# A change to a kernel

A Trainium2 kernel in Tile for eight cores. Each change is traced through the code before it is run; then its result is given, and at the end why.

## The inputs

From the reference program:

~~~python
D_MODEL = 1024
BATCH = 1
SEQ = 2048
DEPTH = 2
CHUNK = 64
N_MIXERS = 2
N_ATTN_LAYERS = (DEPTH + 1) // 2
N_RNN_LAYERS = DEPTH // 2
ATTN_HEADS = 16
ATTN_HEAD_DIM = D_MODEL // ATTN_HEADS
ATTN_WIDTH = ATTN_HEADS * ATTN_HEAD_DIM
Q_BLOCK = 128
RNN_WIDTH = D_MODEL
RNN_BLOCK_WIDTH = 256
RNN_BLOCKS = RNN_WIDTH // RNN_BLOCK_WIDTH
CONV_WIDTH = 4
LRU_C = 8.0
DEEPNORM_ALPHA = (2.0 * DEPTH) ** 0.25
DEEPNORM_BETA = (8.0 * DEPTH) ** -0.25
LN_EPS = 1e-5
kernel_name = "fox_rglru_deepnorm_hybrid"
_drawn_inputs = setup_float32
def setup_float32(seed: int = 0) -> dict:
    key = jax.random.key(0)
    ks = jax.random.split(key, 16)
    nA, nR = N_ATTN_LAYERS, N_RNN_LAYERS
    f32 = jnp.float32
    x = jax.random.normal(ks[0], (BATCH, SEQ, D_MODEL), f32)
    ln_g = 1.0 + 0.02 * jax.random.normal(ks[1], (DEPTH, D_MODEL), f32)
    ln_b = 0.02 * jax.random.normal(ks[2], (DEPTH, D_MODEL), f32)
    attn_w_in = jax.random.normal(ks[3], (nA, D_MODEL, 4 * ATTN_WIDTH + ATTN_HEADS), f32) * D_MODEL ** -0.5
    attn_b_f = jax.random.uniform(ks[4], (nA, ATTN_HEADS), f32, 1.0, 4.0)
    attn_w_out = jax.random.normal(ks[5], (nA, ATTN_WIDTH, D_MODEL), f32) * (ATTN_WIDTH ** -0.5 * DEEPNORM_BETA)
    rnn_w_in = jax.random.normal(ks[6], (nR, D_MODEL, 2 * RNN_WIDTH), f32) * D_MODEL ** -0.5
    rnn_conv_w = jax.random.normal(ks[7], (nR, CONV_WIDTH, RNN_WIDTH), f32) * CONV_WIDTH ** -0.5
    rnn_conv_b = 0.02 * jax.random.normal(ks[8], (nR, RNN_WIDTH), f32)
    rnn_w_a = jax.random.normal(ks[9], (nR, RNN_BLOCKS, RNN_BLOCK_WIDTH, RNN_BLOCK_WIDTH), f32) * RNN_BLOCK_WIDTH ** -0.5
    rnn_b_a = 0.02 * jax.random.normal(ks[10], (nR, RNN_WIDTH), f32)
    rnn_w_i = jax.random.normal(ks[11], (nR, RNN_BLOCKS, RNN_BLOCK_WIDTH, RNN_BLOCK_WIDTH), f32) * RNN_BLOCK_WIDTH ** -0.5
    rnn_b_i = 0.02 * jax.random.normal(ks[12], (nR, RNN_WIDTH), f32)
    a0 = jax.random.uniform(ks[13], (nR, RNN_WIDTH), f32, 0.9, 0.999)
    rnn_lambda = jnp.log(a0) - jnp.log1p(-a0)
    rnn_w_out = jax.random.normal(ks[14], (nR, RNN_WIDTH, D_MODEL), f32) * (RNN_WIDTH ** -0.5 * DEEPNORM_BETA)
    return {
        "x": x, "ln_g": ln_g, "ln_b": ln_b,
        "attn_w_in": attn_w_in, "attn_b_f": attn_b_f, "attn_w_out": attn_w_out,
        "rnn_w_in": rnn_w_in, "rnn_conv_w": rnn_conv_w, "rnn_conv_b": rnn_conv_b,
        "rnn_w_a": rnn_w_a, "rnn_b_a": rnn_b_a, "rnn_w_i": rnn_w_i, "rnn_b_i": rnn_b_i,
        "rnn_lambda": rnn_lambda, "rnn_w_out": rnn_w_out,
    }
def setup_float32(seed=0):
    import zlib
    import numpy as np
    out = dict(_drawn_inputs(seed))
    spreads = {}
    factors = {'rnn_conv_b': 5.87, 'rnn_b_a': 64.0, 'rnn_b_i': 55.859}
    for name, (base, spread) in spreads.items():
        noise = np.random.default_rng([zlib.crc32(name.encode()), seed]).standard_normal(out[name].shape)
        drawn = base * np.exp(spread * noise) if base else spread * noise
        out[name] = __import__('jax').numpy.asarray(drawn.astype(out[name].dtype))
    for name, factor in factors.items():
        out[name] = (out[name] * factor).astype(out[name].dtype)
    return out
def setup_inputs():
    return {k: jnp.asarray(v).astype(jnp.bfloat16) for k, v in setup_float32(0).items()}
~~~

## The kernel

This version passes the check below. Parts that the changes do not touch are left out, as marked.

~~~python
# ... lines 1 to 3 stand in the diff
ALU = mybir.AluOpType
AX = mybir.AxisListType
F32 = mybir.dt.float32
BF = mybir.dt.bfloat16
GROUPS = [list(range(8))]
# ... lines 9 to 14 stand in the diff
    nc = tc.nc
    pid = nc.partition_id()
    x = ins["x"][0]
    w_in = ins["attn_w_in"][0]
    out = outs[0][0]
    P = 128
    with (
        tc.sbuf_pool(name="const", bufs=1) as cp,
        tc.sbuf_pool(name="work", bufs=1) as wp,
        tc.sbuf_pool(name="pt", bufs=4) as ptp,
        tc.psum_pool(name="ps_s", bufs=3) as ps_s,
        tc.psum_pool(name="ps_o", bufs=2) as ps_o,
        tc.psum_pool(name="ps_m", bufs=3) as ps_m,
    ):
        blk, half = (pid & 6) >> 1, pid & 1
# ... lines 30 to 32 left out
        for q in range(2):
            (nc.sync, nc.scalar)[q].dma_start(
                out=xo2[q * 64:(q + 1) * 64], in_=xv[q, bass.ds(pid, 1)].rearrange("o s h d -> (o s) h d"))
        wqk = cp.tile([P, 2, 8, P], BF, name="wqk")
        wvg = cp.tile([P, 8, 258], BF, name="wvg")
        for c in range(2):
            (nc.sync, nc.scalar)[c].dma_start(
                out=wvg[:, :, c * P:(c + 1) * P],
                in_=w_in[:, bass.ds(pid * P + (c + 2) * 1024, P)].rearrange("(k p) e -> p k e", p=P))
        nc.scalar.dma_start(out=wvg[:, :, 256:258],
                            in_=w_in[:, bass.ds(pid * 2 + 4096, 2)].rearrange("(k p) e -> p k e", p=P))
        bfb = cp.tile([P, 2], BF, name="bfb")
        nc.scalar.dma_start(out=bfb[:], in_=ins["attn_b_f"][0:1, bass.ds(pid * 2, 2)].partition_broadcast(P))
        ident = cp.tile([P, P], BF, name="ident")
        nc.gpsimd.memset(ident[:], 0.0)
        nc.gpsimd.affine_select(out=ident[:], in_=ident[:], pattern=[[-1, P]], compare_op=ALU.not_equal,
                                fill=1.0, base=0, channel_multiplier=1)
        xto = wp.tile([P, 4, 8, 64], BF, name="xto", tag="xd")
        order = tc.manual_schedule(engines={mybir.EngineType.PE, mybir.EngineType.Pool})
        order.__enter__()
        for h in range(2):
            tp = ps_m.tile([P, 8, P], BF, name="tp", tag="m")
            for k in range(8):
                nc.tensor.transpose(tp[:, k, :], xo[h][:, k * P:(k + 1) * P], ident[:])
            for q in range(2):
                nc.vector.tensor_copy(out=xto[:, 2 * h + q], in_=tp[:, :, q * 64:(q + 1) * 64])
        xtb = [cp.tile([P, 2, 8, 512], BF, name=f"xt{p}") for p in range(2)]
# ... lines 60 to 122 stand in the diff
            d = eng.dma_start(out=out, in_=in_)
            tc.add_manual_dep(d.ins, sent[after].ins.name,
                              mybir.DependencyInfo(mybir.DependencyClass.Sync, mybir.DependencyReason.DATA),
# ... lines 126 to 131 stand in the diff
        wi = cp.tile([P, 2, 256], BF, name="wi")
        wo2 = cp.tile([P, 8, 1024], BF, name="wo2")
        gb = cp.tile([P, 4, 1024], BF, name="gb")
        wo1v = ins["attn_w_out"][0].rearrange("(k p) e -> p k e", p=P)
        wo2v = ins["rnn_w_out"][0].rearrange("(k p) e -> p k e", p=P)
        for i in range(4):
            later(wo1[:, i * 2:(i + 1) * 2], wo1v[:, i * 2:(i + 1) * 2])
        for i in range(2):
            later(wr[:, :, i * 256:(i + 1) * 256],
                  ins["rnn_w_in"][0, :, bass.ds(blk * 256 + i * 1024, 256)].rearrange("(k p) e -> p k e", p=P))
        for t, name in ((wa, "rnn_w_a"), (wi, "rnn_w_i")):
            later(t[:], ins[name][0, bass.ds(blk, 1)].rearrange("n (k p) d -> p (n k) d", p=P))
        for l in range(2):
            later(gb[:, 2 * l], ins["ln_g"][l:l + 1, :].partition_broadcast(P))
# ... lines 146 to 151 stand in the diff
        mxc = cp.tile([P, 2, 4], F32, name="mxc")
        zs, lss = [None] * 4, [None] * 4
        def project(c):
            s0 = c * 512
            z = zs[c] = wp.tile([P, 4, 2], F32, name=f"z{c}")
            for t in range(4):
                st = c * 4 + t
                pp = ps_m.tile([P, 512], F32, name="pp", tag="m")
                for k in range(8):
                    nc.tensor.matmul(pp[:, 0:258], lhsT=xt[c][:, k, t * P:(t + 1) * P], rhs=wvg[:, k],
                                     start=k == 0, stop=k == 7)
                nc.vector.tensor_copy(out=vaug[:, st, :, 0:64], in_=pp[:, 0:128].rearrange("p (h d) -> p h d", h=2))
                nc.scalar.copy(out=gate[:, st], in_=pp[:, 128:256])
                nc.vector.tensor_tensor(z[:, t], pp[:, 256:258], bfb[:], ALU.add)
                if t == 3:
                    az = wp.tile([P, 4, 2], F32, name="az")
                    nc.scalar.activation(az[:], z[:], ACT.Abs)
                    nc.scalar.activation(az[:], az[:], ACT.Exp, scale=-1.0)
                    nc.scalar.activation(az[:], az[:], ACT.Ln, bias=1.0)
                    ls = lss[c] = wp.tile([P, 4, 2], F32, name=f"ls{c}")
                    nc.vector.scalar_tensor_tensor(ls[:], z[:], 0.0, az[:], ALU.min, ALU.subtract)
# ... lines 173 to 175 left out
                    nc.vector.tensor_tensor(lo, ls[:], hi, ALU.subtract)
                yield
            for i, dst in ((0, qh), (1, kh)):
                pp = ps_m.tile([P, 512], F32, name="pp", tag="m")
                for k in range(8):
                    nc.tensor.matmul(pp[:], lhsT=wqk[:, i, k], rhs=xt[c][:, k], start=k == 0, stop=k == 7)
                sc = 0.125 if i == 0 else 1.0
                nc.vector.tensor_scalar(dst[0][0:64, s0:s0 + 512], pp[0:64, :], sc, None, ALU.mult)
                nc.scalar.mul(dst[1][64:128, s0:s0 + 512], pp[64:128, :], sc)
                yield
            gsl = gate[:, c * 4:(c + 1) * 4].rearrange("p a b -> p (a b)")
            th = wp.tile([P, 512], F32, name="th")
            nc.scalar.activation(th[:], gsl, ACT.Exp, scale=-1.0)
# ... lines 189 to 201 stand in the diff
                    nc.tensor.matmul(nps[:, i, t], lhsT=sq[:, i, t * P:(t + 1) * P], rhs=blk2[:],
                                     start=i + t == 0, stop=i == 1 and t == 3, skip_group_check=True)
            nc.vector.tensor_reduce(mxc[:, :, c], nps[:].rearrange("p a b c -> p a (b c)"), AX.X, ALU.max)
        def cumulate(c):
            ls, hi, lo = lss[c], lspp[:, 0, c * 4:(c + 1) * 4], lspp[:, 1, c * 4:(c + 1) * 4]
            if c < 3:
                nc.vector.tensor_reduce(run[c + 1][:], ls[:].rearrange("p a b -> p b a"), AX.X, ALU.add)
                if c > 0:
                    nc.vector.tensor_tensor(run[c + 1][:], run[c + 1][:], run[c][:], ALU.add)
                nc.vector.tensor_copy(out=runp[:, c + 1, 0], in_=run[c + 1][:])
                nc.vector.tensor_tensor(runp[:, c + 1, 1], run[c + 1][:], runp[:, c + 1, 0], ALU.subtract)
            cps = ps_m.tile([P, 4, 2], F32, name="cps", tag="m")
            cflat = cps[:].rearrange("p a b -> p (a b)")
            mms = [(cflat, ut, hi.rearrange("p a b -> p (a b)")), (cflat, ut, lo.rearrange("p a b -> p (a b)"))]
            for t in range(4):
                for i in range(2):
                    for u in range(t):
                        mms.append((cps[:, t], ones, lspp[:, i, c * 4 + u]))
                    if c > 0:
                        mms.append((cps[:, t], ones, runp[:, c, i]))
            for i, (o, l, r) in enumerate(mms):
                nc.tensor.matmul(o, lhsT=l[:], rhs=r, start=i == 0, stop=i == len(mms) - 1, skip_group_check=True)
            cum = wp.tile([P, 4, 2], F32, name="cum")
            nc.vector.tensor_copy(out=cum[:], in_=cps[:])
            r1 = wp.tile([P, 4, 2], F32, name="r1")
            cview = csrc[:].rearrange("p t (h b j) -> p t h b j", h=2, b=2)
            for piece in range(3):
                src = cum if piece == 0 else r1
                for h in range(2):
                    nc.vector.tensor_copy(out=cview[:, :, 1 - h, :, piece],
                                          in_=src[:, :, h].unsqueeze(2).to_broadcast([P, 4, 2]))
                if piece < 2:
                    for h in range(2):
                        nc.vector.tensor_tensor(r1[:, :, h], src[:, :, h], cview[:, :, 1 - h, 0, piece], ALU.subtract)
        def cum_rows(c):
            s0 = c * 512
            ctp = ps_m.tile([P, 4, P], BF, name="ctp", tag="m")
            for t in range(4):
                nc.tensor.transpose(ctp[:, t], csrc[:, t], ident[:])
            cf = ctp[:].rearrange("p a b -> p (a b)")
            for h in range(2):
# ... lines 243 to 249 stand in the diff
                i0 = max(0, j - 4 * c)
                q0, w = c * 512 + i0 * P, 512 - i0 * P
                s = ps_s.tile([P, 512], F32, name="s", tag="s")
                nc.tensor.matmul(s[:, 0:w], lhsT=kh[h][:, j * P:(j + 1) * P], rhs=qh[h][:, q0:q0 + w],
                                 start=True, stop=True)
                pt = ptp.tile([P, 512], BF, name="pt", tag="pt")
                nc.scalar.activation(pt[:, 0:w], s[:, 0:w], ACT.Exp)
                if j >= 4 * c:
                    nc.gpsimd.affine_select(out=pt[:, 0:P], in_=pt[:, 0:P], pattern=[[1, P]], compare_op=ALU.is_ge,
                                            fill=0.0, base=0, channel_multiplier=-1)
                pts[j] = pt, i0
            n = 0
            for j in range(2):
                weights(j)
            for j in range(nj):
                if j + 2 < nj:
                    weights(j + 2)
                pt, i0 = pts.pop(j)
                for i in range(i0, 4):
                    nc.tensor.matmul(po[:, i], lhsT=pt[:, (i - i0) * P:(i - i0 + 1) * P], rhs=vaug[:, j, h],
                                     start=n == 0, stop=j == nj - 1 and i == 3, skip_group_check=True)
                    n += 1
                yield
# ... lines 273 to 300 stand in the diff
            m = wp.tile([P, 4], F32, name="m")
            def scores(kc):
                s = ps_s.tile([P, 512], F32, name="s", tag="s")
                nc.tensor.matmul(s[:, 0:wid[kc]], lhsT=qh[h][:, qt * P:(qt + 1) * P],
                                 rhs=kh[h][:, kc * 512:kc * 512 + wid[kc]], start=True, stop=True)
                return s
            for kc in range(nch):
                s, w = scores(kc), wid[kc]
                if kc == nch - 1:
                    sm = wp.tile([P, 512], F32, name="th")
                    nc.vector.tensor_copy(out=sm[:, 0:w], in_=s[:, 0:w])
                    nc.gpsimd.affine_select(out=sm[:, w - P:w], in_=sm[:, w - P:w], pattern=[[-1, P]],
                                            compare_op=ALU.is_ge, fill=-3e38, base=0, channel_multiplier=1)
                    s = sm
                nc.vector.tensor_reduce(m[:, kc:kc + 1], s[:, 0:w], AX.X, ALU.max)
            nm = wp.tile([P, 1], F32, name="nm")
            nc.vector.tensor_reduce(nm[:], m[:, 0:nch], AX.X, ALU.max)
            nc.vector.tensor_scalar(nm[:], nm[:], -1.0, None, ALU.mult)
            po = ps_o.tile([P, 4, 65], F32, name="po", tag="o")
            for kc in range(nch):
                s, w = scores(kc), wid[kc]
                pq = ptp.tile([P, 512], BF, name="pt", tag="pt")
                nc.scalar.activation(pq[:, 0:w], s[:, 0:w], ACT.Exp, bias=nm[:])
                if kc == nch - 1:
                    nc.gpsimd.affine_select(out=pq[:, w - P:w], in_=pq[:, w - P:w], pattern=[[-1, P]],
                                            compare_op=ALU.is_ge, fill=0.0, base=0, channel_multiplier=1)
                tpq = ps_m.tile([P, 4, P], BF, name="tpq", tag="m")
                for i in range(w // P):
                    nc.tensor.transpose(tpq[:, i], pq[:, i * P:(i + 1) * P], ident[:])
                pqt = ptp.tile([P, 4, P], BF, name="pt", tag="pt")
                nc.vector.tensor_copy(out=pqt[:, 0:w // P], in_=tpq[:, 0:w // P])
                for i in range(w // P):
                    nc.tensor.matmul(po[:, 0], lhsT=pqt[:, i], rhs=vaug[:, kc * 4 + i, h],
                                     start=kc + i == 0, stop=kc * 4 + i == qt)
            rd = wp.tile([P, 1], F32, name="rdm")
            nc.vector.reciprocal(rd[:], po[:, 0, 64:65])
            nc.vector.scalar_tensor_tensor(og[:, qt, h * 64:(h + 1) * 64], po[:, 0, 0:64], rd[:],
                                           gate[:, qt, h * 64:(h + 1) * 64], ALU.mult, ALU.mult)
# ... lines 339 to 351 left out
        def exchange_o(g):
            pool, tag = ((ps_m, "m"), (ps_o, "o"))[g]
            ogt = wp.tile([P, 8, 2, 64], BF, name=f"ogt{g}")
            tp = pool.tile([P, 8, P], BF, name="tp", tag=tag)
            for r in range(8):
                nc.tensor.transpose(tp[:, r], og[:, g * 8 + r], ident[:])
            for q in range(2):
                nc.vector.tensor_copy(out=ogt[:, :, q],
                                      in_=tp[:, q * 4:(q + 1) * 4].rearrange("p a (b s) -> p (a b) s", s=64))
            gather(g, og_all[g][:].rearrange("p r c -> p (r c)"), ogt[:].rearrange("p r q s -> p (r q s)"),
                   ("rearrange", "R p (S c) -> S p (R c)"))
        def norm_stats(t, g):
            st = wp.tile([P, 2, 6], F32, name=f"st{g}")
            for i in range(2):
                nc.vector.bn_stats(st[:, i], t[:, i * 512:(i + 1) * 512])
            mv = wp.tile([P, 2], F32, name=f"mv{g}")
            nc.vector.bn_aggr(mv[:], st[:])
            rs = wp.tile([P, 1], F32, name=f"rs{g}")
            nc.vector.tensor_scalar(rs[:], mv[:, 1:2], EPS, None, ALU.add)
            nc.gpsimd.tensor_tensor(rs[:], rs[:], nhalf[:], ALU.pow)
            return mv, rs
        def layer2(g):
            pool, tag = ((ps_m, "m"), (ps_s, "s"))[g]
            def bank(name, shape=(P, 512), dt=F32):
                return pool.tile(list(shape), dt, name=name, tag=tag)
            if g == 0:
                fA, fB, fC, fD = (wp.tile([P, 2, 512], F32, name=f"f{i}")[:] for i in range(4))
            else:
                fA, fB, fC, fD = (t[:].bitcast(F32).rearrange("p (c s) -> p c s", c=2) for t in (*qh, *kh))
            t1 = wp.tile([P, 1024], F32, name=f"t1{g}", tag=f"t{g}")
            for i in range(2):
                ph = bank("ph")
                for k in range(8):
                    nc.tensor.matmul(ph[:], lhsT=og_all[g][:, k], rhs=wo1[:, k, i * 512:(i + 1) * 512],
                                     start=k == 0, stop=k == 7)
                    if k % 2 and i + k < 8:
                        yield
# ... lines 389 to 415 stand in the diff
            gs = wp.tile([P, 2, 512], BF, name=f"gs{g}")
            def inproj(ct):
                pu = bank("pu")
                for k in range(8):
                    nc.tensor.matmul(pu[:], lhsT=wr[:, k, ct * P:(ct + 1) * P], rhs=x1r[g][:, :, k],
                                     start=k == 0, stop=k == 7)
                    if k % 2:
                        yield
                return pu
            for ct in range(2):
                pu = yield from inproj(ct)
                nc.vector.tensor_copy(out=ut3[:, ct], in_=pu[:, 509:512])
                nc.scalar.copy(out=u[:, ct, 3:], in_=pu[:])
            yield
            gather(g, halo[:, 8 + 8 * g:16 + 8 * g], ut3[:].rearrange("p c t -> p (c t)"),
                   ("repeat", "R p c -> S p R c"))
            yield
            for ct in range(2):
                pg = yield from inproj(2 + ct)
                th = wp.tile([P, 512], BF, name=f"th{g}")
                nc.scalar.activation(th[:], pg[:], ACT.Tanh, scale=0.5)
                nc.vector.scalar_tensor_tensor(gs[:, ct], th[:], 1.0, pg[:], ALU.add, ALU.mult)
            yield
            nc.vector.tensor_copy(out=u[:, :, 0:3],
                                  in_=halo[:, bass.ds(pid + half * 6 + (8 * g + 1), 1), :].rearrange("p o (c t) -> p (o c) t", t=3))
            uc = wp.tile([P, 2, 512], BF, name=f"uc{g}")
            for ct in range(2):
                pc = bank("pc")
                for t in range(4):
                    nc.tensor.matmul(pc[:], lhsT=diag[:, 2 * t + ct], rhs=u[:, ct, t:t + 512], start=t == 0, stop=t == 3)
                if ct:
                    nc.scalar.activation(uc[:, ct], pc[:], ACT.Identity, bias=cb[:, ct:ct + 1])
# ... lines 448 to 453 stand in the diff
                    pr = bank("pr")
# ... lines 455 to 462 stand in the diff
                for dst, f, i in ((tl, ACT.Tanh, 1), (a2, ACT.Exp, 2), (a, ACT.Exp, 0)):
                    c1 = sp4[:, i, ct:ct + 1]
# ... lines 465 to 472 stand in the diff
            nc.vector.scalar_tensor_tensor(bt, ti[:], 1.0, uc[:], ALU.add, ALU.mult)
            hl = fA
            for ct in range(2):
                nc.vector.tensor_tensor(bt[:, ct], bt[:, ct], a2[:, ct], ALU.mult)
                nc.vector.tensor_tensor_scan(hl[:, ct], a[:, ct], bt[:, ct], 0.0, ALU.mult, ALU.add)
            nc.vector.tensor_copy(out=myend[:, 1], in_=hl[:, :, 511])
            yield
            gather(g, ends[g][:].rearrange("p r a c -> p r (a c)"), myend[:].rearrange("p a c -> p (a c)"),
                   ("repeat", "R p c -> S p R c"))
            ev = ends[g][:].rearrange("p (n q) a c -> p n q a c", q=2)
            for q in range(2):
                s0 = 4 + 8 * g + 4 * q
                nc.vector.tensor_tensor(full[:, s0:s0 + 4], ev[:, :, q, 0], full[:, s0 - 4:s0], ALU.mult)
                nc.vector.tensor_tensor(full[:, s0:s0 + 4], full[:, s0:s0 + 4], ev[:, :, q, 1], ALU.add)
            cin = wp.tile([P, 2], F32, name=f"cin{g}")
            nc.vector.tensor_copy(out=cin[:], in_=full[:, bass.ds(half * 4 + blk + 8 * g, 1), :].rearrange("p o c -> p (o c)"))
            y = wp.tile([P, 8, 2, 64], BF, name=f"y{g}", tag=f"xh{g}")
            for ct in range(2):
                nc.vector.tensor_tensor_scan(hl[:, ct], a[:, ct], bt[:, ct], cin[:, ct:ct + 1], ALU.mult, ALU.add)
                nc.vector.scalar_tensor_tensor(y[:, :, ct], hl[:, ct].rearrange("p (r s) -> p r s", s=64), 0.5,
                                               gs[:, ct].rearrange("p (r s) -> p r s", s=64), ALU.mult, ALU.mult)
            yield
            ya = wp.tile([P, 2, 8, 64], BF, name=f"ya{g}", tag=f"u{g}")
            gather(g, ya[:].rearrange("p c r s -> p c (r s)"), y[:].rearrange("p r c s -> p r (c s)"),
                   ("rearrange", "R p S (c s) -> S p c (R s)"), sizes={"c": 2})
            yield
            t2 = wp.tile([P, 1024], F32, name=f"t2{g}", tag=f"t{g}")
            for i in range(2):
                ph = bank("ph")
                for k in range(8):
                    nc.tensor.matmul(ph[:], lhsT=ya[:, k % 2, k // 2 * 2:k // 2 * 2 + 2].rearrange("p a b -> p (a b)"),
                                     rhs=wo2[:, k, i * 512:(i + 1) * 512], start=k == 0, stop=k == 7)
                    if k % 2 and i + k < 8:
                        yield
                nc.vector.scalar_tensor_tensor(t2[:, i * 512:(i + 1) * 512], x1[:, i * 512:(i + 1) * 512], ALPHA,
                                               ph[:], ALU.mult, ALU.add)
            mv, rs = norm_stats(t2, g)
            nc.vector.scalar_tensor_tensor(t2[:], t2[:], mv[:, 0:1], gb[:, 2], ALU.subtract, ALU.mult)
            ob = wp.tile([P, 1024], BF, name=f"ob{g}", tag=f"ti{g}")
            nc.vector.scalar_tensor_tensor(ob[:], t2[:], rs[:], gb[:, 3], ALU.mult, ALU.add)
# ... lines 513 to 516 left out
                                  in_=every[g][q * 64:(q + 1) * 64])
        def go(gen, n=1000):
            for _ in range(n):
                if next(gen, "end") == "end":
                    return
        def both(*parts):
            left = [n for _, n in parts]
            total = max(left)
            for step in range(total):
                for i, (gen, n) in enumerate(parts):
                    want = (step + 1) * n // total
# ... lines 528 to 600 stand in the diff
~~~

## The check

Each version is built for the chip and then run in the instruction-level simulator with its race detector on. The run must end, and the outputs must be finite and agree with the reference within bounds. A version can fail by a data race, a semaphore race, a deadlock, NaN or inf, wrong values, a read of memory that it has not written, or a refusal by the build. The simulator fills memory that was never written with NaN and refuses most reads of bytes that still belong to an earlier tile. Tile gives a tile its slot at its first write; tiles of one tag take their slots in the order in which the code first writes them, while other ready work may be reordered; a deadlock over slots is found when the kernel is built.

## Change 1, to the kernel above

~~~diff
--- before.py
+++ after.py
@@ -1,3 +1,4 @@
+import struct
 import concourse.bass as bass
 from concourse import mybir
 ACT = mybir.ActivationFunctionType
@@ -9,6 +10,8 @@
 ALPHA = 4.0 ** 0.25
 EPS = 1e-5
 SAFE = 4900.0
+PAIR1 = struct.unpack("<f", struct.pack("<I", 0x3F803F80))[0]
+PAIRM1 = struct.unpack("<f", struct.pack("<I", 0xBF80BF80))[0]
 def input_shard_spec():
     return {}
 def kernel(tc, ins, outs):
@@ -60,63 +63,40 @@
         xt = [xtb[p // 2][:, p % 2] for p in range(4)]
         with tc.collective(replica_groups=GROUPS, shared_outs=[t[:] for t in xtb], sems=4, stream="x") as cc:
             sent = []
-            for p in range(4):
+            def send_x(p):
                 cc.remote_dma_broadcast_einops(xt[p], xto[:, p], remote_sem=cc.sems[p],
                                                repeat="R p k s -> S p k (R s)")
                 sent.append(cc.last_trigger)
+            send_x(0)
+            send_x(1)
+            ones = cp.tile([P, P], BF, name="ones")
+            nc.gpsimd.memset(ones[:], 1.0)
+            ut = cp.tile([P, P], BF, name="ut")
+            nc.gpsimd.affine_select(out=ut[:], in_=ones[:], pattern=[[1, P]], compare_op=ALU.is_ge,
+                                    fill=0.0, base=0, channel_multiplier=-1)
+            blk2 = cp.tile([P, 2], BF, name="blk2")
+            nc.gpsimd.memset(blk2[:], 0.0)
+            for h in range(2):
+                nc.gpsimd.memset(blk2[h * 64:(h + 1) * 64, h:h + 1], 1.0)
+            qh = [cp.tile([P, 2048], BF, name=f"qh{h}") for h in range(2)]
+            kh = [cp.tile([P, 2048], BF, name=f"kh{h}") for h in range(2)]
+            for h in range(2):
+                b = 64 * (1 - h)
+                q2, k2 = qh[h][:].bitcast(F32), kh[h][:].bitcast(F32)
+                nc.gpsimd.memset(q2[b:b + 64], 0.0)
+                nc.gpsimd.memset(k2[b:b + 64], 0.0)
+                nc.gpsimd.memset(k2[b:b + 3], PAIR1)
+                nc.gpsimd.memset(q2[b + 32:b + 35], PAIRM1)
+            vaug = cp.tile([P, 16, 2, 65], BF, name="vaug")
+            nc.gpsimd.memset(vaug[:, :, :, 64:65], 1.0)
+            gate = cp.tile([P, 16, P], BF, name="gate")
+            og = cp.tile([P, 16, P], BF, name="og")
+            csrc = cp.tile([P, 4, P], BF, name="csrc")
+            nc.gpsimd.memset(csrc[:], 0.0)
+            send_x(2)
+            send_x(3)
             for p in range(4):
                 cc.wait_inc(cc.sems[p], 16, acquire=[xt[p]])
-        ones = cp.tile([P, P], BF, name="ones")
-        nc.gpsimd.memset(ones[:], 1.0)
-        ut = cp.tile([P, P], BF, name="ut")
-        nc.gpsimd.affine_select(out=ut[:], in_=ones[:], pattern=[[1, P]], compare_op=ALU.is_ge,
-                                fill=0.0, base=0, channel_multiplier=-1)
-        blk2 = cp.tile([P, 2], BF, name="blk2")
-        nc.gpsimd.memset(blk2[:], 0.0)
-        for h in range(2):
-            nc.gpsimd.memset(blk2[h * 64:(h + 1) * 64, h:h + 1], 1.0)
-        qh = [cp.tile([P, 2048], BF, name=f"qh{h}") for h in range(2)]
-        kh = [cp.tile([P, 2048], BF, name=f"kh{h}") for h in range(2)]
-        for h in range(2):
-            b = 64 * (1 - h)
-            nc.gpsimd.memset(qh[h][b:b + 64, :], 0.0)
-            nc.vector.memset(kh[h][b:b + 64, :], 0.0)
-            nc.vector.memset(kh[h][b:b + 3, :], 1.0)
-            nc.gpsimd.memset(qh[h][b + 32:b + 35, :], -1.0)
-        vaug = cp.tile([P, 16, 2, 65], BF, name="vaug")
-        nc.gpsimd.memset(vaug[:, :, :, 64:65], 1.0)
-        gate = cp.tile([P, 16, P], BF, name="gate")
-        og = cp.tile([P, 16, P], BF, name="og")
-        csrc = cp.tile([P, 4, P], BF, name="csrc")
-        nc.gpsimd.memset(csrc[:], 0.0)
-        vrows = cp.tile([32, P], BF, name="vrows")
-        for i, name in enumerate(("rnn_conv_b", "rnn_b_a", "rnn_b_i", "rnn_lambda")):
-            nc.sync.dma_start(out=vrows[i * 2:(i + 1) * 2, :],
-                              in_=ins[name][0, bass.ds(blk * 256, 256)].rearrange("(c p) -> c p", p=P))
-        for t in range(4):
-            nc.sync.dma_start(out=vrows[8 + 2 * t:10 + 2 * t, :],
-                              in_=ins["rnn_conv_w"][0, t, bass.ds(blk * 256, 256)].rearrange("(c p) -> c p", p=P))
-        for i, name in enumerate(("ln_g", "ln_b")):
-            nc.sync.dma_start(out=vrows[16 + i * 8:24 + i * 8, :], in_=ins[name][0].rearrange("(c p) -> c p", p=P))
-        pvp = ps_m.tile([P, 32], BF, name="pvp", tag="m")
-        nc.tensor.transpose(pvp[:], vrows[:], ident[0:32, 0:32])
-        pv = cp.tile([P, 32], F32, name="pv")
-        nc.vector.tensor_copy(out=pv[:], in_=pvp[:])
-        cb, cw, g1, b1 = pv[:, 0:2], pv[:, 8:16], pv[:, 16:24], pv[:, 24:32]
-        hb = cp.tile([P, 4], F32, name="hb")
-        nc.vector.tensor_scalar(hb[:], pv[:, 2:6], 0.5, None, ALU.mult)
-        spt = cp.tile([P, 3, 2], F32, name="spt")
-        nc.scalar.activation(spt[:, 0], pv[:, 6:8], ACT.Abs)
-        nc.scalar.activation(spt[:, 1], spt[:, 0], ACT.Exp, scale=-1.0)
-        nc.scalar.activation(spt[:, 1], spt[:, 1], ACT.Ln, bias=1.0)
-        nc.vector.tensor_scalar(spt[:, 2], pv[:, 6:8], 0.0, 4.0, ALU.min, ALU.mult)
-        sp4 = cp.tile([P, 3, 2], F32, name="sp4")
-        nc.vector.scalar_tensor_tensor(sp4[:, 0], spt[:, 1], -4.0, spt[:, 2], ALU.mult, ALU.add)
-        nc.vector.tensor_scalar(sp4[:, 1], sp4[:, 0], -1.0, None, ALU.mult)
-        nc.vector.tensor_scalar(sp4[:, 2], sp4[:, 0], 2.0, None, ALU.mult)
-        diag = cp.tile([P, 8, P], BF, name="diag")
-        for i in range(8):
-            nc.gpsimd.tensor_scalar(diag[:, i], ident[:], cw[:, i:i + 1], None, ALU.mult)
         nhalf = cp.tile([P, 1], F32, name="nhalf")
         nc.gpsimd.memset(nhalf[:], -0.5)
         def later(out, in_, after=3, eng=nc.sync):
@@ -126,6 +106,13 @@
                               reason="x first")
         for c in range(2):
             later(wqk[:, c], w_in[:, bass.ds(pid * P + c * 1024, P)].rearrange("(k p) e -> p k e", p=P), after=0)
+        vrows = cp.tile([16, P], BF, name="vrows")
+        for i, name in enumerate(("rnn_conv_b", "rnn_b_a", "rnn_b_i", "rnn_lambda")):
+            later(vrows[i * 2:(i + 1) * 2, :],
+                  ins[name][0, bass.ds(blk * 256, 256)].rearrange("(c p) -> c p", p=P), after=0)
+        for t in range(4):
+            later(vrows[8 + 2 * t:10 + 2 * t, :],
+                  ins["rnn_conv_w"][0, t, bass.ds(blk * 256, 256)].rearrange("(c p) -> c p", p=P), after=0)
         wo1 = cp.tile([P, 8, 1024], BF, name="wo1")
         wr = cp.tile([P, 8, 512], BF, name="wr")
         wa = cp.tile([P, 2, 256], BF, name="wa")
@@ -146,6 +133,26 @@
             later(gb[:, 2 * l + 1], ins["ln_b"][l:l + 1, :].partition_broadcast(P))
         for i in range(4):
             later(wo2[:, i * 2:(i + 1) * 2], wo2v[:, i * 2:(i + 1) * 2])
+        pv = cp.tile([P, 16], F32, name="pv")
+        hb = cp.tile([P, 4], F32, name="hb")
+        spt = cp.tile([P, 3, 2], F32, name="spt")
+        sp4 = cp.tile([P, 3, 2], F32, name="sp4")
+        diag = cp.tile([P, 8, P], BF, name="diag")
+        cb, cw = pv[:, 0:2], pv[:, 8:16]
+        def channel_vectors():
+            pvp = ps_m.tile([P, 16], BF, name="pvp", tag="m")
+            nc.tensor.transpose(pvp[:], vrows[:], ident[0:16, 0:16])
+            nc.vector.tensor_copy(out=pv[:], in_=pvp[:])
+            nc.vector.tensor_scalar(hb[:], pv[:, 2:6], 0.5, None, ALU.mult)
+            nc.scalar.activation(spt[:, 0], pv[:, 6:8], ACT.Abs)
+            nc.scalar.activation(spt[:, 1], spt[:, 0], ACT.Exp, scale=-1.0)
+            nc.scalar.activation(spt[:, 1], spt[:, 1], ACT.Ln, bias=1.0)
+            nc.vector.tensor_scalar(spt[:, 2], pv[:, 6:8], 0.0, 4.0, ALU.min, ALU.mult)
+            nc.vector.scalar_tensor_tensor(sp4[:, 0], spt[:, 1], -4.0, spt[:, 2], ALU.mult, ALU.add)
+            nc.vector.tensor_scalar(sp4[:, 1], sp4[:, 0], -1.0, None, ALU.mult)
+            nc.vector.tensor_scalar(sp4[:, 2], sp4[:, 0], 2.0, None, ALU.mult)
+            for i in range(8):
+                nc.gpsimd.tensor_scalar(diag[:, i], ident[:], cw[:, i:i + 1], None, ALU.mult)
         lspp = cp.tile([P, 2, 16, 2], BF, name="lspp")
         run = [cp.tile([P, 2], F32, name=f"run{c}") for c in range(4)]
         runp = cp.tile([P, 4, 2, 2], BF, name="runp")
@@ -189,13 +196,15 @@
             nc.vector.tensor_scalar(th[:], th[:], 3e38, 1.0, ALU.min, ALU.add)
             nc.vector.reciprocal(th[:], th[:])
             nc.vector.tensor_tensor(gsl, gsl, th[:], ALU.mult)
-        def norms(c):
+        def squares(c):
             s0 = c * 512
-            sq = wp.tile([P, 2, 512], BF, name="sq")
+            sq = wp.tile([P, 2, 512], BF, name=f"sq{c % 2}")
             for i, t in ((0, qh), (1, kh)):
                 for h in range(2):
                     r = t[h][h * 64:(h + 1) * 64, s0:s0 + 512]
                     nc.gpsimd.tensor_tensor(sq[h * 64:(h + 1) * 64, i], r, r, ALU.mult)
+            return sq
+        def norms(c, sq):
             nps = ps_m.tile([P, 2, 4, 2], F32, name="nps", tag="m")
             for i in range(2):
                 for t in range(4):
@@ -243,7 +252,7 @@
                 b = 64 * (1 - h)
                 nc.vector.tensor_copy(out=qh[h][b:b + 3, s0:s0 + 512], in_=cf[b:b + 3, :])
                 nc.vector.tensor_copy(out=kh[h][b + 32:b + 35, s0:s0 + 512], in_=cf[b + 32:b + 35, :])
-        def attend(c, h, keep=None):
+        def attend(c, h):
             po = ps_o.tile([P, 4, 65], F32, name="po", tag="o")
             nj, pts = 4 * c + 4, {}
             def weights(j):
@@ -273,28 +282,30 @@
             rd = wp.tile([P, 4, 1], F32, name="rd")
             nc.vector.reciprocal(rd[:], po[:, :, 64:65])
             ogv = og[:, c * 4:(c + 1) * 4, h * 64:(h + 1) * 64]
-            dst = ogv if keep is None else wp.tile([P, 4, 64], BF, name="ot")[:]
             for i in range(4):
-                nc.vector.scalar_tensor_tensor(dst[:, i], po[:, i, 0:64], rd[:, i],
+                nc.vector.scalar_tensor_tensor(ogv[:, i], po[:, i, 0:64], rd[:, i],
                                                gate[:, c * 4 + i, h * 64:(h + 1) * 64], ALU.mult, ALU.mult)
-            if keep is not None:
-                nc.vector.copy_predicated(ogv, keep[:].unsqueeze(2).to_broadcast([P, 4, 64]), dst)
-        def check_range():
-            mx = cp.tile([P, 2], F32, name="mx")
-            nc.vector.tensor_reduce(mx[:], mxc[:], AX.X, ALU.max)
-            mx1 = cp.tile([1, 2], F32, name="mx1")
-            nc.gpsimd.tensor_reduce(mx1[:], mx[:], AX.C, ALU.max)
-            pr = cp.tile([1, 1], F32, name="pr")
+        def check_range(g):
+            mx = cp.tile([P, 2], BF, name=f"mx{g}")
+            nc.vector.tensor_reduce(mx[:], mxc[:, :, 0:2 * g + 2], AX.X, ALU.max)
+            mp = ps_m.tile([1, 2, P], F32, name="mp", tag="m")
+            for i in range(2):
+                nc.tensor.matmul(mp[:, i], lhsT=mx[:, i:i + 1], rhs=ident[:], start=i == 0, stop=i == 1,
+                                 skip_group_check=True)
+            mx1 = cp.tile([1, 2], F32, name=f"mx1{g}")
+            nc.vector.tensor_reduce(mx1[:], mp[:], AX.X, ALU.max)
+            pr = cp.tile([1, 1], F32, name=f"pr{g}")
             nc.vector.tensor_tensor(pr[:], mx1[:, 0:1], mx1[:, 1:2], ALU.mult)
-            safe = cp.tile([1, 1], mybir.dt.int32, name="safe")
+            safe = cp.tile([1, 1], mybir.dt.int32, name=f"safe{g}")
             nc.vector.tensor_scalar(safe[:], pr[:], SAFE, None, ALU.is_le)
-            safeb = cp.tile([1, 1], BF, name="safeb")
-            nc.vector.tensor_scalar(safeb[:], pr[:], SAFE, None, ALU.is_le)
-            bp = ps_m.tile([P, 1], F32, name="bp", tag="m")
-            nc.tensor.matmul(bp[:], lhsT=ones[0:1, :], rhs=safeb[:], start=True, stop=True)
-            keep = cp.tile([P, 4], mybir.dt.int32, name="keep")
-            nc.vector.tensor_copy(out=keep[:], in_=bp[:].to_broadcast([P, 4]))
-            return safe, keep
+            return safe
+        def repair(g, safe):
+            E = mybir.EngineType
+            flag = nc.values_load(safe[:], engines=[E.PE, E.Activation, E.DVE, E.Pool], min_val=0, max_val=1)
+            with tc.If(flag == 0):
+                for h in range(2):
+                    for qt in range(g * 8, g * 8 + 8):
+                        attend_max(h, qt)
         def attend_max(h, qt):
             nch = qt // 4 + 1
             wid = [min(512, (qt + 1) * P - kc * 512) for kc in range(nch)]
@@ -389,27 +400,28 @@
                 nc.vector.scalar_tensor_tensor(t1[:, i * 512:(i + 1) * 512], xo[g][:, i * 512:(i + 1) * 512], ALPHA,
                                                ph[:], ALU.mult, ALU.add)
             mv, rs = norm_stats(t1, g)
+            nmr = wp.tile([P, 1], F32, name=f"nmr{g}")
+            nc.vector.scalar_tensor_tensor(nmr[:], mv[:, 0:1], -1.0, rs[:], ALU.mult, ALU.mult)
             xh = wp.tile([P, 1024], BF, name=f"xh{g}", tag=f"xh{g}")
-            nc.vector.tensor_scalar(xh[:], t1[:], mv[:, 0:1], rs[:], ALU.subtract, ALU.mult)
+            x1 = wp.tile([P, 1024], BF, name=f"x1{g}")
+            nc.scalar.activation(xh[:, 512:], t1[:, 512:], ACT.Identity, bias=nmr[:], scale=rs[:])
+            nc.vector.tensor_scalar(xh[:, 0:512], t1[:, 0:512], mv[:, 0:1], rs[:], ALU.subtract, ALU.mult)
+            for i in range(2):
+                sl = slice(i * 512, (i + 1) * 512)
+                nc.vector.tensor_tensor(x1[:, sl], xh[:, sl], gb[:, 0, sl], ALU.mult)
+                nc.vector.tensor_tensor(x1[:, sl], x1[:, sl], gb[:, 1, sl], ALU.add)
             yield
             tp = bank("tp", (P, 8, P), BF)
             for k in range(8):
-                nc.tensor.transpose(tp[:, k], xh[:, k * P:(k + 1) * P], ident[:])
+                nc.tensor.transpose(tp[:, k], x1[:, k * P:(k + 1) * P], ident[:])
             xd = wp.tile([P, 4, 2, 8, 64], BF, name="xd", tag="xd")
-            for k in range(8):
-                src = tp[:, k].rearrange("p (h s) -> p h s", h=2)
-                if k % 2:
-                    nc.scalar.activation(xd[:, 0, :, k], src, ACT.Identity, bias=b1[:, k:k + 1], scale=g1[:, k:k + 1])
-                else:
-                    nc.vector.tensor_scalar(xd[:, 0, :, k], src, g1[:, k:k + 1], b1[:, k:k + 1], ALU.mult, ALU.add)
+            nc.vector.tensor_copy(out=xd[:, 0, 0], in_=tp[:, :, 0:64])
+            nc.scalar.copy(out=xd[:, 0, 1], in_=tp[:, :, 64:])
             for n in range(1, 4):
-                nc.vector.tensor_copy(out=xd[:, n], in_=xd[:, 0])
+                (nc.scalar.copy if n == 3 else nc.vector.tensor_copy)(out=xd[:, n], in_=xd[:, 0])
             yield
             gather(g, x1r[g].rearrange("p r k s -> p r (k s)"), xd[:].rearrange("p n h k s -> p (n h) (k s)"),
                    ("rearrange", "R p S c -> S p R c"))
-            x1 = wp.tile([P, 1024], BF, name=f"x1{g}")
-            nc.vector.tensor_tensor(x1[:], xh[:], gb[:, 0], ALU.mult)
-            nc.vector.tensor_tensor(x1[:], x1[:], gb[:, 1], ALU.add)
             yield
             u = wp.tile([P, 2, 3 + 512], BF, name=f"u{g}", tag=f"u{g}")
             ut3 = wp.tile([P, 2, 3], BF, name=f"ut3{g}")
@@ -448,6 +460,7 @@
                 else:
                     nc.vector.tensor_scalar(uc[:, ct], pc[:], cb[:, ct:ct + 1], None, ALU.add)
             yield
+            myend = wp.tile([P, 2, 2], F32, name=f"myend{g}")
             tr, ti = fA, wp.tile([P, 2, 512], BF, name=f"ti{g}", tag=f"ti{g}")
             for i, w in ((0, wa), (1, wi)):
                 for ct in range(2):
@@ -455,8 +468,8 @@
                     for k in range(2):
                         nc.tensor.matmul(pr[:], lhsT=w[:, k, ct * P:(ct + 1) * P], rhs=uc[:, k],
                                          start=k == 0, stop=k == 1)
-                    nc.scalar.activation((tr, ti)[i][:, ct], pr[:], ACT.Tanh,
-                                         bias=hb[:, 2 * i + ct:2 * i + ct + 1], scale=0.5)
+                    nc.scalar.activation((tr, ti)[i][:, ct], pr[:], ACT.Tanh, bias=hb[:, 2 * i + ct:2 * i + ct + 1],
+                                         scale=0.5, accum_out=myend[:, 0, ct:ct + 1] if i == 0 else None)
             yield
             a, tl, a2 = fB, fC, fD
             for ct in range(2):
@@ -465,8 +478,6 @@
                     nc.scalar.activation(dst[:, ct], tr[:, ct], f, bias=c1, scale=c1)
                 nc.vector.scalar_tensor_tensor(a2[:, ct], a2[:, ct], 1.0, tl[:, ct], ALU.add, ALU.mult)
             nc.scalar.activation(a2, a2, ACT.Sqrt, scale=0.25)
-            myend = wp.tile([P, 2, 2], F32, name=f"myend{g}")
-            nc.vector.tensor_reduce(myend[:, 0], tr, AX.X, ALU.add)
             nc.vector.scalar_tensor_tensor(myend[:, 0], myend[:, 0], 512.0, sp4[:, 0], ALU.add, ALU.mult)
             nc.scalar.activation(myend[:, 0], myend[:, 0], ACT.Exp)
             bt = fC
@@ -528,73 +539,75 @@
                     go(gen, want - (n - left[i]))
                     left[i] = n - want
         def attends(*args):
-            for c, h, keep in args:
-                yield from attend(c, h, keep)
+            for c, h in args:
+                yield from attend(c, h)
         p = [project(c) for c in range(4)]
-        at0 = attends((0, 0, None), (0, 1, None))
-        at1 = attends((1, 0, None), (1, 1, None))
-        at2 = attends((2, 0, None))
+        at0 = attends((0, 0), (0, 1))
+        at1 = attends((1, 0), (1, 1))
+        at2 = attends((2, 0), (2, 1), (3, 0), (3, 1))
+        l0, l1 = layer2(0), layer2(1)
         go(p[0])
+        sq0 = squares(0)
         go(p[1], 2)
         cumulate(0)
         go(p[1], 2)
         cum_rows(0)
         go(p[1])
-        norms(0)
-        both((p[2], 2), (at0, 2))
+        norms(0, sq0)
+        sq1 = squares(1)
+        channel_vectors()
+        both((p[2], 1), (at0, 2))
         cumulate(1)
-        both((p[2], 2), (at0, 3))
+        both((p[2], 2), (at0, 4))
         cum_rows(1)
-        both((p[2], 3), (at0, 4))
-        norms(1)
-        both((p[3], 2), (at1, 4))
+        norms(1, sq1)
+        go(at0)
+        both((p[2], 2), (at1, 8))
+        safe = check_range(0)
+        both((p[2], 2), (at1, 8))
+        sq2 = squares(2)
+        go(at1)
+        repair(0, safe)
+        exchange_o(0)
+        go(p[3], 2)
         cumulate(2)
-        both((p[3], 2), (at1, 4))
+        go(p[3], 2)
         cum_rows(2)
-        both((p[3], 3), (at1, 4))
-        go(at1, 2)
+        both((l0, 8), (at2, 8))
+        norms(2, sq2)
+        go(p[3])
+        sq3 = squares(3)
         cumulate(3)
-        norms(2)
-        norms(3)
-        go(at1)
-        safe, keep = check_range()
-        go(at2, 5)
+        go(at2, 4)
+        go(l0, 1)
         cum_rows(3)
+        go(at2, 2)
+        go(l0, 1)
+        norms(3, sq3)
+        go(at2, 8)
+        safe = check_range(1)
+        both((l0, 8), (at2, 8))
+        go(l0, 1)
+        go(at2, 2)
+        go(l0, 1)
+        both((l0, 8), (at2, 8))
+        go(l0, 1)
+        go(at2, 4)
+        go(l0, 1)
+        go(at2, 3)
+        go(l0, 1)
         go(at2)
-        flag = nc.values_load(safe[:], engines=[mybir.EngineType.PE, mybir.EngineType.Activation,
-                                                mybir.EngineType.DVE, mybir.EngineType.Pool],
-                              min_val=0, max_val=1)
-        with tc.If(flag == 0):
-            for h in range(2):
-                for qt in range(16):
-                    attend_max(h, qt)
-        l0, l1 = layer2(0), layer2(1)
-        at3 = attends((2, 1, keep), (3, 0, keep), (3, 1, keep))
-        exchange_o(0)
-        go(at3, 8)
-        both((l0, 8), (at3, 8))
-        go(at3, 6)
-        go(l0, 1)
-        go(at3, 4)
-        go(l0, 1)
-        go(at3, 6)
-        both((l0, 8), (at3, 8))
-        go(l0, 1)
-        go(at3)
+        repair(1, safe)
         exchange_o(1)
         go(l0, 1)
-        go(l0, 9)
-        go(l0, 2)
+        go(l0, 1)
+        go(l1, 8)
+        go(l0, 1)
+        go(l0, 8)
+        go(l1, 2)
+        go(l1, 1)
         go(l1, 8)
         go(l1, 1)
-        go(l0, 1)
-        go(l1, 1)
-        go(l0, 1)
-        go(l1, 8)
-        go(l1, 2)
-        go(l0, 1)
-        go(l1, 9)
-        go(l1, 2)
         go(l0)
         go(l1)
         order.__exit__(None, None, None)
~~~

### Trace

1. Hunks in order.
 - `struct` import; `PAIR1`, `PAIRM1` constants.
 - x sends become `send_x`; 0 and 1 go out, then Pool constants, then 2 and 3; kh/qh constants through F32 views. The vector block leaves.
 - `vrows` becomes [16,P], loaded by `later(..., after=0)`.
 - The writes of `pv`, `hb`, `spt`, `sp4`, `diag` move into `channel_vectors`; `pvp` is [P,16] on tag m.
 - `norms` splits into `squares` (tags sq0/sq1) and `norms(c, sq)`.
 - `attend` loses `keep`; `check_range(g)` uses PE matmuls against the identity on tag m; `repair(g, safe)` holds the If.
 - `layer2`: `nmr`, x1 formed before the transposes, new xd copies.
 - `myend` moves up; its sum comes from `accum_out`.
 - The main order is rewritten.

2. Constants. 0x3F80 is bf16 1.0, so 0x3F803F80 is a pair of ones; 0xBF80BF80 is a pair of minus ones. Both are finite fp32 patterns and survive the round trip through a Python float. `qh` [P,2048] BF seen as F32 is 1024 words, the whole row. For h=0, b=64: zeros on 64..127, ones in kh 64..66, minus ones in qh 96..98. For h=1, b=0: ones 0..2, minus ones 32..34. These are the rows of the old code, and later `cum_rows` writes qh b..b+2 and kh b+32..b+34. The bytes are equal to before.

3. Do sends 2 and 3 after the memsets leave a wait unmet? Each `send_x(p)` appends to `sent`, four entries by the time `later` with `after=3` runs. `cc.wait_inc(cc.sems[p], 16, ...)` still follows all four sends in program order, and every core sends all its parts before its first wait. No constant reads received x. `xto[:, 2]` and `xto[:, 3]` are copied by DVE from PE transposes issued earlier, so Pool is not waiting on itself.

4. vrows. Rows 0..7 come from four vectors of two rows, rows 8..15 from four taps. All 16 rows are written before `nc.tensor.transpose(pvp[:], vrows[:], ident[0:16, 0:16])`. Output is BF like the input, with 16 columns, an even dense run, so the Trainium skill's PSUM page (paired 2-byte transpose writes) gives each element its own address. `cb` is 0:2, hb source 2:6, lambda 6:8, `cw` 8:16: same columns as before. `g1`, `b1` had their visible reads in the removed xd lines. The call sits before any l0 step, so `diag`, `hb`, `sp4` are written before use.

5. squares and norms. p has seven steps: four t yields, two q/k yields, one tail. squares(0) follows go(p[0]); squares(1) follows go(p[1]). p[2] gets 1+2+2+2=7, complete before squares(2). p[3] gets 2+2 then all, before squares(3). Tag sq0 is rewritten by squares(2) after norms(0) in PE order; sq1 by squares(3) after norms(1). No reader is pending on a later issue. Neither Pool nor PE order has the reuse ahead of the release.

6. cumulate needs `lss[c]`, set at t==3. cumulate(0) follows p[0], (1) p[1], (2) p[2], and (3) all of p[3]. `csrc` alternates cumulate(c), cum_rows(c) for all four, so it is never overwritten before its transposes.

7. Does an attend outrun its rows? at0 starts after cum_rows(0); at1 after cum_rows(1). at2 starts after cum_rows(2). at2 lengths are 12, 12, 16, 16. Steps before cum_rows(3): 8+4=12. Block (3,0) starts at step 25, which falls in the `both((l0, 8), (at2, 8))` after check_range(1), steps 23 to 30. cum_rows(3) is long issued, and p[3] gave vaug and gate.

8. check_range. g=0 reads mxc columns 0:2, written by norms(0) and norms(1). g=1 reads 0:4 after norms(3). `mp` is 2*128*4=1024 bytes, one bank. The i=0 matmul has start, clearing the bank's bits; i=1 has no start and writes columns 128..255 whose bits are clear, so it overwrites. Each product is a row of mx against the identity, exact in bf16. Rounding mx to bf16 moves the product by under one percent; 4900 is 70 squared, while fp32 exp reaches about 88, so the threshold tolerates that. The reduction is a max, not a sum, so rounding the output loses no accumulation. Names for g=0,1 are mx0, mx1, mx10, mx11: no shared tag.

9. repair. g=0 covers qt 0..7, keys to chunk 1, all written. g=1 covers 8..15, keys to chunk 3. Each runs after every attend writing those og tiles, and before the exchange that reads them: go(at1), repair(0), exchange_o(0); go(at2), repair(1), exchange_o(1). Unlike the old single If, repair(1) sits inside l0, so its slots matter.

10. l0 yields: 7 in the first projection, 8 after x1, 9 after xd, 10 after the gather, 18 after two inproj, 19, 20 after halo, 28, 29, 30 after uc, 31 after gates. Calls give 8, 9, 10, 18, 19, 20, 28, 29, 30, 31, then repair(1). At 8, 9, 10, 31 no m tile is open. At 18 and 28 `pu` or `pg` is full but unread; the next call is go(l0,1), which reads it. Inside `both`, at2 uses only the PSUM tags s and o. So no m tile is held across cumulate, norms, check_range or the If, and three m banks suffice. The halo gather was read at step 30; no gather is open at the If as printed.

11. After exchange_o(1): l0 32, 33 (ends gather), l1 8, l0 34 (ya gather), l0 eight more to its end, l1 10, 11, 19, 20, then the rest. `full` for g=1 needs l0's slots, written at l0 step 33. l1's fA..fD over qh/kh are first written after step 30, past all attends and repair(1). Per g the printed gathers are still o, x, halo, ends, ya. The body of `gather` and the backing of `x1r` are left out; should x1r lie over xt, its gather still follows go(p[3]).

12. layer2 arithmetic. `nmr` is -mean*rs; activation gives rs*t - mean*rs, equal to the DVE half. x1 uses gb[:,0] and gb[:,1] of layer 0. xh is written in both halves before each slice read. tp is [P,8,128] BF, one bank; `tp[:, :, 0:64]` goes to xd[:,0,0] as (k,s) and `64:` to xd[:,0,1], the old layout. DVE and ACT both read that bank; the ordering of same-bank pairs within a tensor is automatic. All of xd n=1..3 is filled.

13. accum_out. For i==0 each ct writes `myend[:, 0, ct:ct+1]`, fp32 sums of tanh over 512, as the removed reduction gave. The Trainium skill's activation page lists such an accumulator output; whether it starts from zero per instruction is not stated there. The DVE op then reads both columns. Column 1 still comes from hl before the gather.

14. Space: one more sq tile of 2 KiB, `ot` and half of vrows and pv gone; growth is small and the total has left-out parts.

15. No fault followed. The riskiest new access is the chunk 3 attends in at2, closed by `cum_rows(3)` standing at step 12 of 56; next, repair(1) amid l0, closed by the empty m tag at step 31. Residual doubt rests on the accumulator start and the bf16 max output. The forecast is a pass.

Verdict before the run: it passes the check (chance of passing: 80 in 100).

### Result

The version passed the check.

## Why change 1 passed

A near version read memory that it had not written, or went out of bounds:

~~~text
concourse.bass_interp.WorkerFailure: Worker process crashed during simulation: 1 (exit code 1), 2 (exit code 1), 3 (exit code 1), 4 (exit code 1), 5 (exit code 1), 7 (exit code 1), 8 (exit code 1)
Worker 1 raised ValueError: vrows_202: access pattern [[256, 4], [1, 256]] at element offset 1024, with 2-byte elements, spans bytes [0, 512) of each partition, counted from the tensor's first byte there, but the tensor's bytes there are [0, 256). On trn2 a run past the end does not wrap into the next partition: it lands on whatever is allocated after the tensor in the same one. Keep the access inside the tensor, or allocate one tensor that covers the whole range
[cut]
~~~

From that version to this one:

~~~diff
--- before.py
+++ after.py
@@ -12,4 +12,5 @@
 SAFE = 4900.0
 PAIR1 = struct.unpack("<f", struct.pack("<I", 0x3F803F80))[0]
+PAIRM1 = struct.unpack("<f", struct.pack("<I", 0xBF80BF80))[0]
 def input_shard_spec():
     return {}
@@ -86,5 +87,5 @@
                 nc.gpsimd.memset(k2[b:b + 64], 0.0)
                 nc.gpsimd.memset(k2[b:b + 3], PAIR1)
-                nc.gpsimd.memset(q2[b + 32:b + 35], -PAIR1)
+                nc.gpsimd.memset(q2[b + 32:b + 35], PAIRM1)
             vaug = cp.tile([P, 16, 2, 65], BF, name="vaug")
             nc.gpsimd.memset(vaug[:, :, :, 64:65], 1.0)
@@ -110,6 +111,7 @@
             later(vrows[i * 2:(i + 1) * 2, :],
                   ins[name][0, bass.ds(blk * 256, 256)].rearrange("(c p) -> c p", p=P), after=0)
-        later(vrows[8:16].rearrange("(t c) p -> t c p", c=2),
-              ins["rnn_conv_w"][0, :, bass.ds(blk * 256, 256)].rearrange("t (c p) -> t c p", p=P), after=0)
+        for t in range(4):
+            later(vrows[8 + 2 * t:10 + 2 * t, :],
+                  ins["rnn_conv_w"][0, t, bass.ds(blk * 256, 256)].rearrange("(c p) -> c p", p=P), after=0)
         wo1 = cp.tile([P, 8, 1024], BF, name="wo1")
         wr = cp.tile([P, 8, 512], BF, name="wr")
~~~

The change reloads `vrows` under `later(..., after=0)`, and the partition side of one of those loads is where the near version was refused. The passing version writes the conv taps as four loads, `later(vrows[8 + 2 * t:10 + 2 * t, :], ...)`, for t = 0..3. Each destination is a plain dim-0 slice of two partitions by 128 elements, so rows 8..15 are filled inside the tensor.

The near version used one load into `vrows[8:16].rearrange("(t c) p -> t c p", c=2)`. A row holds 128 bf16 elements, 256 bytes. The message's pattern `[[256, 4], [1, 256]]` at offset 1024 starts at row 8 (8 × 128) and steps two rows at a time, four times. Its 256-element run is the two dims c and p merged, 512 bytes. The refusal says a run past the end does not wrap into the next partition.

The Trainium skill's DMA page gives the same rule: the partition comes from dim 0 only, and later steps act inside that partition's row. So the odd rows 9, 11, 13 and 15 would not have been reached, and the data would have gone past the row's end. Per that page such a DMA builds and runs on trn2 but mis-addresses; not run here.

The four-load form also stood in the kernel before the change.

The other lines that differ, `-PAIR1` against `PAIRM1`, play no part in this message. Negating the float flips only the top bit of the word, 0xBF803F80, so the low bf16 of each pair would have stayed +1.0. That is a separate fault of values, which step 2 of the trace rules out for the passing version.

The trace in hindsight. The forecast was right. Step 4 comes nearest: rows 0..7 and 8..15 are all written. It counts rows but never asks whether each destination moves between partitions through dim 0 alone, so the main risk was only partly closed, and step 15 names the chunk 3 attends instead.

Step 14 is false: "half of vrows and pv gone". Only `pv` halves, from 128 to 64 bytes per partition; `vrows` goes from 32 to 16 partitions and keeps 256 bytes in each.

The recounts in steps 5, 7, 10 and 11 hold: seven project steps, 56 attend steps, `cum_rows(3)` at 12, and l0's 34 yields up to the ya gather.

Step 11 left `gather` and the backing of `x1r` unseen. The pass shows only that, in the simulator and on these inputs, step 13's accumulator start and step 8's bf16 maximum do no harm beyond the bounds.

To carry over. When loads into an SBUF tile are moved or merged into one DMA, write out the destination's step and count pairs and check that only dim 0 moves between partitions and that the rest stays within one row's bytes.
